# A change to a kernel

A Trainium2 kernel in raw Bass. Each change is traced through the code before it is run; then its result is given, and at the end why.

## The inputs

From the reference program:

~~~python
D_MODEL = 1024
BATCH = 1
SEQ = 256
DEPTH = 2
PL_DIM = 256
N_EVEN = (DEPTH + 1) // 2
N_ODD = DEPTH // 2
CONV_A_WIDTH = D_MODEL
CONV_A_KERNEL = 3
GDN_HEADS = 8
GDN_HEAD_DIM = 128
GDN_WIDTH = GDN_HEADS * GDN_HEAD_DIM
GDN_CONV_KERNEL = 4
GDN_CHUNK = 64
HGRN_HEAD_DIM = 128
HGRN_WIDTH = 2 * D_MODEL
HGRN_HEADS = HGRN_WIDTH // HGRN_HEAD_DIM
HGRN_CHUNK = 32
EVEN_IN = 4 * CONV_A_WIDTH + 4 * GDN_WIDTH + 2 * GDN_HEADS
EVEN_MIX = CONV_A_WIDTH + GDN_WIDTH
ODD_IN = 4 * HGRN_WIDTH
ODD_MIX = HGRN_WIDTH
DEEPNORM_ALPHA = (2.0 * DEPTH) ** 0.25
DEEPNORM_BETA = (8.0 * DEPTH) ** -0.25
NORM_EPS = 1e-5
DEPTH_2 = 1
N_MIXERS = 3
RMS_EPS = 1e-6
BLOCK = 128
NEG = -1e30
SWA_HEAD_DIM = 64
SWA_HEADS = D_MODEL // SWA_HEAD_DIM
SWA_KV_HEADS = SWA_HEADS // 8
SWA_GROUP = SWA_HEADS // SWA_KV_HEADS
WINDOW = 128
SB_HEAD_DIM = 64
SB_HEADS = D_MODEL // SB_HEAD_DIM
RET_QK_DIM = 256
RET_HEADS = D_MODEL // RET_QK_DIM
RET_V_DIM = 2 * RET_QK_DIM
D_FF = 4 * D_MODEL
def setup_inputs(seed=0):
    out = dict(first_inputs(seed))
    for name, value in second_inputs(seed + 1).items():
        if name != "x":
            out[name + "_2"] = value
    return out
def setup_inputs(seed=0):
    import zlib
    import numpy as np
    out = dict(_drawn_inputs(seed))
    spreads = {}
    factors = {'gdn_norm_g': 8.0,
     'lower_bounds': 8.0,
     'hgrn_norm_g': 8.0,
     'attn_norm_2': 6.432,
     'mlp_norm_2': 9.416,
     'final_norm_2': 8.113,
     'swa_sinks_2': 8.0}
    for name, (base, spread) in spreads.items():
        noise = np.random.default_rng([zlib.crc32(name.encode()), seed]).standard_normal(out[name].shape)
        drawn = base * np.exp(spread * noise) if base else spread * noise
        out[name] = __import__('jax').numpy.asarray(drawn.astype(out[name].dtype))
    for name, factor in factors.items():
        out[name] = (out[name] * factor).astype(out[name].dtype)
    return out
~~~

## The kernel

This version passes the check below. Parts that the changes do not touch are left out, as marked.

~~~python
from contextlib import ExitStack
import concourse.bass as bass
from concourse import mybir
F32 = mybir.dt.float32
F32R = mybir.dt.float32r
I32 = mybir.dt.int32
ALU = mybir.AluOpType
ACT = mybir.ActivationFunctionType
AX_X = mybir.AxisListType.X
P = 128
T = 256
NT = T // P
D = 1024
KT = D // P
COLS = 512
RAWK = 4
SPLK = 2
# ... lines 18 to 23 stand in the diff
AD = 64
ALPHA = 4.0 ** 0.25
EPS = 1e-5
RMS_EPS = 1e-6
LEVELS = [1, 2, 4, 8, 16, 32, 64]
STACK_A = 96
CONV_A, LB, LNG, LNB, ATTN, MLPN, GDNG, HGRNG, STACK_B = 0, 24, 56, 72, 88, 96, 104, 105, 106
C_ID, C_UPTO, C_AFTER, C_ONES = 0, P, 2 * P, 3 * P
C_NEG = 4 * P
C_NEG1T = C_NEG + len(LEVELS) * P
C_PICK = C_NEG1T + P
C_DIST = C_PICK + 3 * 192 + P // 2
C_ALL = C_DIST + 3 * P
# ... lines 37 to 39 left out
GD_PARTS = ("gd_k", "gd_q", "gd_v", "gd_z")
GD_COLUMNS = {"gd_q": 0, "gd_k": 1, "gd_v": 2, "gd_z": 3}
HG_PARTS = ("hg_f", "hg_q", "hg_v", "hg_z")
# ... lines 43 to 46 left out
FIRST_YA = 4 * GH
FIRST_OUT = FIRST_YA + 4 * KT
GD_STEPS = FIRST_OUT + SKEW
def load_list():
# ... lines 51 to 55 left out
    out = [(name, pair, 0, 0) for pair in range(GH // 2) for name in GD_PARTS]
    out += chunks("hcbz", 0, KT) + out_projection("out_even")
    out += [("pl", 0, 0, 0)] + chunks("gate", 0, 2)
    out += [(name, pair, 0, 0) for pair in range(HH // 2) for name in HG_PARTS] + out_projection("out_odd")
    out += [("pl", 1, 0, 0)] + chunks("gate", 2, 2)
# ... lines 61 to 64 left out
LOADS = load_list()
SPLITS = 2 * len(LOADS)
FIRST_SPLIT = {}
UNITS_DONE = {}
for _n, (_name, _i, _g, _half) in enumerate(LOADS):
# ... lines 70 to 75 stand in the diff
for _i in range(HH // 2):
    UNITS_DONE[("qf", _i)] = UNITS_DONE[("hg_q", _i)]
    UNITS_DONE[("vz", _i)] = UNITS_DONE[("hg_z", _i)]
GROUPS = [("x_t", 0), ("x_t", 1)] + [(name, p) for p in range(GH // 2) for name in ("gd_kq", "gd_vz")] + [("hcbz", j) for j in range(KT)]
# ... lines 80 to 91 left out
TURNED = {g: i + 1 for i, g in enumerate(g for g in GROUPS if g not in UNITS_DONE)}
# ... lines 93 to 95 left out
GDN_AT = {GDN_FIRST[half] + n: (half, s) for half in range(2) for s, n in enumerate(GDN_BEHIND)}
# ... lines 97 to 104 left out
def part_count(layer, first, second):
    return 4 * layer + 2 * first + second + 1
def build(nc, a, consts, out):
    with ExitStack() as ctx:
        def sem(name):
            return ctx.enter_context(nc.semaphore(name))
        def sb(name, shape, dt=F32, stack=ctx):
            return stack.enter_context(nc.sbuf_tensor(name, shape, dt))
        raw = sb("raw", [P, NRAW, SPLK * COLS])
        whi = sb("whi", [P, NSPL, SPLK * COLS], F32R)
        wlo = sb("wlo", [P, NSPL, SPLK * COLS], F32R)
        con = sb("con", [P, C_ALL])
# ... lines 117 to 119 left out
        xtok = sb("xtok", [P, NT, D])
# ... lines 121 to 134 left out
        after = con[:, C_AFTER:C_AFTER + P]
# ... lines 136 to 141 left out
        with ExitStack() as ph:
# ... lines 143 to 147 left out
            tail_w = sb("tail_w", [P, KT, 16], stack=ph)
            tail_hi = sb("tail_hi", [P, KT, 16], F32R, stack=ph)
            tail_lo = sb("tail_lo", [P, KT, 16], F32R, stack=ph)
            gate_rows = sb("gate_rows", [P, 2, GH], stack=ph)
            gt = sb("gt", [P, 9, NT, GH], stack=ph)
            kn = sb("kn", [P, 4, NT, GH], stack=ph)
            GAF = sb("GAF", [P, 2, 4 * P], stack=ph)
# ... lines 155 to 164 left out
            stA = GAF[0:STACK_A, 0, 0:P]
# ... lines 166 to 177 left out
        zt = sb("zt", [P, NT, D])
        gb = sb("gb", [P, 2, D])
        eg = sb("eg", [P, 2, COLS])
# ... lines 181 to 203 left out
        SB = [low_banks[:, 0:512], low_banks[:, 512:1024]]
        SB += [ctx.enter_context(nc.psum_tensor(f"bank{i}", [P, 512], F32)) for i in (2, 3)]
        raw_ready = [sem(f"raw_ready{i}") for i in range(NRAW)]
# ... lines 207 to 212 stand in the diff
        consts_loaded = sem("consts_loaded")
        stacks_loaded = sem("stacks_loaded")
        tail_loaded = sem("tail_loaded")
        taps_loaded = sem("taps_loaded")
        rows_loaded = sem("rows_loaded")
# ... lines 218 to 223 left out
        tail_split = sem("tail_split")
        tail_low = sem("tail_low")
# ... lines 226 to 322 left out
        def unit_slot(u):
            return raw[:, u % NRAW, :]
        def weights(c, part):
            name, i, g, half = c
            k0 = (g * KT + half * RAWK + part * SPLK) * P
            def rows(w, n=SPLK):
                return w[k0:k0 + n * P, :].rearrange("(k p) c -> p k c", p=P)
            def wide(w):
                return w[part * RAWK * P:(part + 1) * RAWK * P, :].rearrange("(k p) c -> p k c", p=P)
            if name in GD_COLUMNS:
                first = (4 + GD_COLUMNS[name]) * D + i * 2 * P
                return wide(a["w_in_even"][0][:, first:first + 2 * P])
            if name == "hcbz":
                return rows(a["w_in_even"][0][:, 0:4 * D]).rearrange("p k (s c) -> p k s c", s=4)[:, :, :, i * P:(i + 1) * P]
            if name in HG_COLUMNS:
                first = HG_COLUMNS[name] * 2 * D + i * 2 * P
                return wide(a["w_in_odd"][0][:, first:first + 2 * P])
            if name == "pl":
                return a["w_pl"][i][part * P:(part + 1) * P, :].rearrange("(k p) c -> p k c", p=P)
# ... lines 342 to 345 left out
            return rows(w[:, col * COLS:(col + 1) * COLS])
        ready_at = []
        total = [0] * NRAW
        for u in range(SPLITS):
            total[u % NRAW] += 16 * {"kv_att": 6, "hcbz": 2}.get(LOADS[u // 2][0], 1)
            ready_at.append(total[u % NRAW])
# ... lines 352 to 356 left out
        @block.sync
        def _(sp):
            def load_x(c):
# ... lines 360 to 378 stand in the diff
                    w = a["swa_w_qkv_2"][0][k0:k0 + SPLK * P, AH * AD:AH * AD + 2 * P]
                    w = w.rearrange("(k p) c -> p k c", p=P)
                    d = dst.rearrange("p (k c) -> p k c", k=SPLK)
                    for j in range(4):
                        sp.dma_start(d[:, :, j * AD:(j + 1) * AD], w[:, :, (j // 2) * AD:(j // 2 + 1) * AD]).then_inc(raw_ready[slot], 16)
                    for r in range(2):
                        sp.dma_start(d[:, :, (2 + r) * P:(3 + r) * P], w[:, :, P:2 * P]).then_inc(raw_ready[slot], 16)
                elif c[0] == "hcbz":
                    d, w = dst.rearrange("p (k s c) -> p k s c", k=SPLK, s=4), weights(c, part)
                    for k in range(SPLK):
                        sp.dma_start(d[:, k], w[:, k]).then_inc(raw_ready[slot], 16)
                else:
                    w = weights(c, part)
                    sp.dma_start(dst.rearrange("p (k c) -> p k c", k=w.shape[1]), w).then_inc(raw_ready[slot], 16)
            for i in range(NT):
                sp.wait_ge(final_done, 2 * i + 1)
                sp.dma_start(out[0, i * P:(i + 1) * P, 0:COLS], zt[:, i, 0:COLS]).then_inc(stored, 16)
        @block.gpsimd
        def _(pool):
            def scales(t):
# ... lines 399 to 401 left out
                pool.tensor_tensor(dg[:, t % 2, :].rearrange("p (u c) -> p u c", u=4), ident.unsqueeze(1).broadcast_to([P, 4, P]),
                                   rsum[:, t % 2, :].unsqueeze(2).broadcast_to([P, 4, P]), ALU.mult).then_inc(att_scale, 1)
            for u in range(SPLITS):
                pool.wait_ge(hi_done, u + 1)
# ... lines 406 to 411 stand in the diff
                pool.tensor_tensor(wlo[:, slot, first:2 * half], unit_slot(u)[:, first:2 * half], whi[:, slot, first:2 * half].bitcast(F32),
                                   ALU.subtract).then_inc(lo_done, 1)
                beside = u - FIRST_SPLIT[("q_att", 1, 0)] - AHEAD
# ... lines 415 to 420 left out
        def _(pe):
# ... lines 422 to 430 left out
            def unit_ready(u=None):
# ... lines 432 to 434 left out
                pe.wait_ge(lo_done, u + 1)
                slot = u % NSPL
                return (whi[:, slot, :].rearrange("p (k c) -> p k c", k=SPLK), wlo[:, slot, :].rearrange("p (k c) -> p k c", k=SPLK))
            def feature_unit(name, i, q, xh, xl, tiles=4):
# ... lines 439 to 442 left out
                for kk in range(SPLK):
                    k = q * SPLK + kk
# ... lines 445 to 461 left out
            def transposes(name, first, src, source_ready, counts, halves=range(2)):
                for c in halves:
                    pe.wait_ge(source_ready, counts[c])
                    group_start(name, first + c)
                    bank = pair_of(name, first + c)
                    for b in range(2):
                        for j in range(2):
                            for t in range(NT):
                                k = 4 * c + 2 * b + j
                                last = pe.transpose(bank[b][:, j * T + t * P:j * T + (t + 1) * P], src[:, t, k * P:(k + 1) * P], ident)
                    last.then_inc(turned, 1)
# ... lines 473 to 493 left out
            def layer_tail(layer):
# ... lines 495 to 511 left out
                for k in range(2):
                    wh, wl = unit_ready(first + 16 + k)
                    for t in range(NT):
                        tok = slice(t * P, (t + 1) * P)
                        for c in range(2):
                            cols = slice(c * COLS, (c + 1) * COLS)
# ... lines 518 to 537 left out
            def p_transposes(layer):
                pe.wait_ge(p_loaded, 16 * (layer + 1))
                for k in range(2):
                    for t in range(NT):
                        last = pe.transpose(SB[0][:, k * T + t * P:k * T + (t + 1) * P], ptk[:, t, k * P:(k + 1) * P], ident)
# ... lines 543 to 549 stand in the diff
                    last = three(SB[1][0:16, 0:T], (tail_hi[:, k, :], tail_lo[:, k, :]), (x_hi[:, k, :], x_lo[:, k, :]),
                                 start=(k == 0), stop=(k == KT - 1))
                last.then_inc(tail_out, 1)
# ... lines 553 to 557 left out
            def wide_unit(half, bank, xh, xl, tokens_out=False, u=None):
                if u is None:
                    u = at["unit"]
                    at["unit"] += 1
                pe.wait_ge(lo_done, u + 1)
# ... lines 563 to 568 stand in the diff
                            ops = (xh[:, k, cols], xl[:, k, cols]), (wh[:, kk, :], wl[:, kk, :])
                        else:
                            ops = (wh[:, kk, cols], wl[:, kk, cols]), (xh[:, k, :], xl[:, k, :])
# ... lines 572 to 585 stand in the diff
                    for t in range(NT):
                        last = pe.matmul(bank[:, 2 * i + t:2 * i + t + 1], cv[:, 0, i * T + t * P:i * T + (t + 1) * P], ones[:, 0:1],
                                         start=True, stop=True)
                last.then_inc(k_sums, 1)
            def gate_sums_of():
                pe.wait_ge(gates_ready, 1)
                pe.matmul(SB[3][:, 0:GH], after, gt[:, 5, 0, :], start=True, stop=True)
                pe.matmul(SB[3][:, GH:2 * GH], upto, gt[:, 5, 1, :], start=True, stop=True).then_inc(gate_sums, 1)
# ... lines 594 to 597 left out
            def gdn(half, s):
                for g in range(2):
                    if (s, g) not in PE_STEPS:
                        continue
                    A, B = SB[2 * g], SB[2 * g + 1]
                    tok = slice(g * P, (g + 1) * P)
# ... lines 604 to 682 left out
            for n in range(GD_STEPS):
                if n < FIRST_YA:
                    gd_dense(n)
                elif n < FIRST_OUT:
# ... lines 687 to 702 stand in the diff
                if n in GDN_AT:
                    gdn(*GDN_AT[n])
            layer_tail(0)
            def tokens_of(buf, par, i, t):
                return buf[:, par, i * T + t * P:i * T + (t + 1) * P]
            def hg_dense(g):
                p, part, half = g // 8, HG_PARTS[g // 2 % 4], g % 2
                group = "qf" if part in ("hg_f", "hg_q") else "vz"
# ... lines 711 to 715 left out
                last = wide_unit(half, pair_of(group, p)[1 if part in ("hg_f", "hg_z") else 0], x_hi, x_lo, part == "hg_v",
                                 u=FIRST_SPLIT[("hg_f", 0, 0)] + g)
# ... lines 718 to 817 left out
            for t in range(11):
                if t < 8:
# ... lines 820 to 825 left out
                    for j in range(2):
                        part = slice(j * AD, (j + 1) * AD)
# ... lines 828 to 848 left out
                if t >= 3:
# ... lines 850 to 854 left out
                    for j in range(2):
                        part = slice(j * AD, (j + 1) * AD)
# ... lines 857 to 893 left out
        def _(act):
# ... lines 895 to 899 left out
            def settle(sem_):
                raised[id(sem_)] = raised.get(id(sem_), 0) + 1
                act.wait_ge(sem_, raised[id(sem_)])
            def tables(name):
                if at.get("tables") != name:
                    at["tables"] = name
                    act.preload_act_table_set(name)
            def split_until(end):
                while at["unit"] < min(end, SPLITS):
                    u = at["unit"]
                    act.wait_ge(raw_ready[u % NRAW], ready_at[u])
                    if u >= NSPL:
                        act.wait_ge(split_used, u - NSPL + 1)
                        act.wait_ge(lo_done, u - NSPL + 1)
                    act.activation(whi[:, u % NSPL, :], unit_slot(u), ACT.Copy).then_inc(hi_done, 1)
                    at["unit"] += 1
            def group_ready(name, i):
                if (name, i) in UNITS_DONE:
                    act.wait_ge(split_used, UNITS_DONE[(name, i)])
                else:
                    act.wait_ge(turned, TURNED[(name, i)])
            def take_hi(src, hi, base, parts=range(4)):
                for b in parts:
                    act.wait_ge(xf_done, base + b + 1)
                    act.activation(hi[:, 2 * b:2 * b + 2, :], src[:, b % 2, :].rearrange("p (k t) -> p k t", k=2), ACT.Copy).then_inc(xhi_done, 1)
                    settle(xhi_done)
            def take_p(layer):
                act.wait_ge(p_t, layer + 1)
                act.activation(p_hi[:, :, :], SB[0][:, :].rearrange("p (k t) -> p k t", k=2), ACT.Copy).then_inc(p_hi_done, 1)
                settle(p_hi_done)
            def load_rows(layer):
                act.dma_start(ptk[:, :, :], a["p"][layer, 0].rearrange("(t p) c -> p t c", p=P)).then_inc(p_loaded, 16)
                act.dma_start(gb[:, 0, :], a["ln_g"][layer:layer + 1, :].broadcast_to([P, D])).then_inc(norm_rows, 16)
                act.dma_start(gb[:, 1, :], a["ln_b"][layer:layer + 1, :].broadcast_to([P, D])).then_inc(norm_rows, 16)
            def rstd(n, eps):
                tables(LOG_TABLES)
                act.wait_ge(mean_done, n + 1)
# ... lines 937 to 955 stand in the diff
                    SB[1][:, T:T + 32].rearrange("p (t s h) -> p t s h", t=2, s=2), ACT.Copy).then_inc(tail_copied, 1)
                settle(tail_copied)
                link(act.activation(gt[:, 2, :, :], gt[:, 0, :, :], ACT.Tanh, scale=0.5))
                tables(LOG_TABLES)
                act.wait_ge(rows_loaded, 32)
                act.activation(gate_rows[:, 0, :], gate_rows[:, 0, :], ACT.Exp).then_inc(gates_tanh, 1)
# ... lines 962 to 967 left out
            PART = {"k": (0, GH, 0), "q": (1, 0, 1), "v": (2, 2 * GH, 0)}
            def conv_taps(p, part):
                si, col, b = PART[part]
                group_ready("gd_" + part, p)
                bank = pair_of("gd_vz" if part == "v" else "gd_kq", p)[b]
                if p == 0 and part == "k":
                    act.wait_ge(cols_taken, 1)
                if p > 0 and part == "k":
                    act.wait_ge(k_sums, p)
                for i in range(2):
                    w = 3 * 24 + GD_COLUMNS["gd_" + part] * GH + 2 * p + i
                    cols = slice(i * T, (i + 1) * T)
                    act.activation(cv[:, si, cols], bank[:, cols], ACT.Identity, scale=colA[:, w:w + 1]).then_inc(conv_tap, 1)
                    settle(conv_tap)
            def conv_gate(p, part):
                si = PART[part][0]
                act.wait_ge(conv_done, 2 * (3 * p + si) + 2)
                dst = {"k": kT, "q": qT, "v": vT}[part][:, 2 * p:2 * p + 2, :]
# ... lines 986 to 1002 left out
            def gdn(half, s):
# ... lines 1004 to 1028 left out
                if s == 20:
                    for g in range(2):
                        act.wait_ge(gdn_vector, dve_step(half, 20, g))
                        hh = 4 * half + 2 * g
                        act.activation(yb_hi[:, hh:hh + 2, :], VB[:, g, :].rearrange("p (h t) -> p h t", h=2), ACT.Copy).then_inc(gdn_hi, 1)
                        settle(gdn_hi)
            def ya(j):
# ... lines 1036 to 1039 left out
                act.activation(hs[:, :], bank[0][:, 0:T], ACT.Copy).then_inc(h_copied, 1)
# ... lines 1041 to 1043 left out
            def ya_first(j):
# ... lines 1045 to 1047 left out
                w = CONV_A + 2 * 8 + j
                act.activation(yf[:, :], pair_of("hcbz", j)[0][:, T:2 * T], ACT.Identity, scale=colB[:, w:w + 1]).then_inc(ya_tap, 1)
                settle(ya_tap)
            def ya_high(j):
                act.wait_ge(ya_done, j + 1)
# ... lines 1053 to 1059 stand in the diff
                        conv_taps(p, "k")
                    if r == 4:
                        conv_gate(p, "k")
# ... lines 1063 to 1067 left out
                        conv_gate(p, "v")
                        gain(p)
                if n == 8:
# ... lines 1071 to 1081 stand in the diff
                    if r == 4:
                        ya(j)
                    if r == 5:
# ... lines 1085 to 1090 left out
                if n + 1 in GDN_FIRST:
                    tables(LOG_TABLES)
                    if n + 1 == GDN_FIRST[0]:
                        act.wait_ge(gate_sums, 1)
                        act.activation(gt[:, 6, :, :], SB[3][:, 0:2 * GH].rearrange("p (t h) -> p t h", t=2), ACT.Exp).then_inc(gate_exp, 1)
# ... lines 1096 to 1113 left out
            def ln_high(layer, t):
                for c in range(2):
                    act.wait_ge(ln_turned, part_count(layer, t, c))
                    act.activation(ya_hi[:, 4 * c:4 * c + 4, t * P:(t + 1) * P], pair_of(OUT[layer], c)[t][:, :].rearrange("p (k t) -> p k t", k=4),
                        ACT.Copy).then_inc(ln_hi, 1)
                    settle(ln_hi)
            def gate_at(layer, c, t):
# ... lines 1121 to 1123 left out
                else:
                    act.wait_ge(split_used, FIRST_SPLIT[("gate", 2 * layer + c, 0)] + 4)
# ... lines 1126 to 1129 left out
            def x2_high(layer, c, t):
                act.wait_ge(x2_turned, part_count(layer, c, t))
                bank, tok = pair_of(OUT[layer], c)[t], slice(t * P, (t + 1) * P)
                if layer == 0:
                    act.activation(x_hi[:, 4 * c:4 * c + 4, tok], bank[:, :].rearrange("p (k t) -> p k t", k=4), ACT.Copy).then_inc(x2_hi, 1)
# ... lines 1135 to 1185 left out
            def hg_move(p, n):
# ... lines 1187 to 1190 left out
                act.activation(ranked(p, n + 1)[:, :, :, 0:s], hw[:, n % 2, :].rearrange("p (m b c) -> p m b c", b=2, c=8 * s)[:, :, :, 0:s],
                               ACT.Copy).then_inc(hg_moved, 1)
                settle(hg_moved)
            def hg_value(p):
# ... lines 1195 to 1197 left out
                act.activation(vtok[:, p % 2, :], pair_of("vz", p)[0][:, :], ACT.Copy).then_inc(hg_v, 1)
# ... lines 1199 to 1219 left out
            def hg_high(p):
                act.wait_ge(hg_y, p + 1)
                hi = (ya_hi, yb_hi)[p // 4]
                act.activation(hi[:, 2 * (p % 4):2 * (p % 4) + 2, :], SB[3][:, :].rearrange("p (h t) -> p h t", h=2), ACT.Copy).then_inc(hg_hi, 1)
# ... lines 1224 to 1253 left out
            act.dma_start(sink_row[:, :], a["swa_sinks_2"][0:1, :].broadcast_to([P, AH])).then_inc(sinks_loaded, 16)
            act.dma_start(gb[:, 0, :], a["final_norm_2"].rearrange("(o n) -> o n", o=1).broadcast_to([P, D])).then_inc(norm_rows, 16)
            split_until(FIRST_SPLIT[("q_att", 1, 0)] + AHEAD)
            for t in range(11):
                if t < 4:
                    split_until(FIRST_SPLIT[("q_att", 1, 0)] + t + 1 + AHEAD)
                if t < 8:
# ... lines 1261 to 1263 left out
                    for r in range(4):
                        head, tile = r % 2, r // 2
                        part = lg[:, t % 3, 3 * head * P + tile * T:3 * head * P + T + tile * P]
                        act.activation(part, part, ACT.Exp, bias=st_att[:, t % 2, 1, r:r + 1], accum_out=st_att[:, t % 2, 3, r:r + 1]).then_inc(act_chain, 1)
# ... lines 1268 to 1270 left out
                if 2 <= t < 10:
# ... lines 1272 to 1275 left out
                    act.activation(pt[:, t % 2, 4 * P:6 * P], SB[3][:, 0:2 * P], ACT.Copy).then_inc(att_pt, 1)
                    settle(att_pt)
                if t >= 3:
                    act.wait_ge(att_o, t - 2)
                    act.activation(ya_hi[:, t - 3, :], SB[(t - 3) % 2][:, 0:T], ACT.Copy).then_inc(att_hi, 1)
# ... lines 1281 to 1284 left out
            for c in range(8):
                split_until(FIRST_SPLIT[("up", c, 0)] + 4 + AHEAD)
                bank = pair_of("up", c)
                for b in range(2):
                    act.wait_ge(relu_done, 2 * c + b + 1)
                    link(act.activation(bank[b][:, :], bank[b][:, :], ACT.Square))
                    act.activation(act_tiles(c)[0][:, 2 * b:2 * b + 2, :], bank[b][:, :].rearrange("p (k t) -> p k t", k=2), ACT.Copy).then_inc(a_hi_done, 1)
# ... lines 1292 to 1299 left out
            act.dma_start(out[0, 0:P, COLS:D], zt[:, 0, COLS:D]).then_inc(stored, 16)
            act.wait_ge(final_done, 4)
            act.dma_start(out[0, P:T, COLS:D], zt[:, 1, COLS:D]).then_inc(stored, 16)
            act.wait_ge(stored, 64)
        @block.vector
        def _(vec):
# ... lines 1306 to 1309 left out
            def settle(sem_):
                raised[id(sem_)] = raised.get(id(sem_), 0) + 1
                vec.wait_ge(sem_, raised[id(sem_)])
            def group_ready(name, i):
                if (name, i) in UNITS_DONE:
                    vec.wait_ge(split_used, UNITS_DONE[(name, i)])
# ... lines 1316 to 1319 left out
            def take(name, first, src, hi, lo, base, gain=None, offset=None, parts=range(4)):
                def low(b):
                    vec.wait_ge(xhi_done, base + b + 1)
                    vec.tensor_tensor(lo[:, 2 * b:2 * b + 2, :], src[:, b % 2, :].rearrange("p (k t) -> p k t", k=2),
                        hi[:, 2 * b:2 * b + 2, :].bitcast(F32), ALU.subtract).then_inc(x_ready, 1)
                    settle(x_ready)
                for b in parts:
# ... lines 1327 to 1343 left out
                    if half == 1:
                        free(name, first + c)
                    if b > parts[0]:
# ... lines 1347 to 1356 stand in the diff
            def gates():
                vec.wait_ge(tail_copied, 1)
                vec.wait_ge(rows_loaded, 32)
                link(vec.tensor_tensor(gt[:, 1, :, :], gt[:, 1, :, :], gate_rows[:, 1, :].unsqueeze(1).broadcast_to([P, NT, GH]), ALU.add))
# ... lines 1361 to 1367 left out
                vec.scalar_tensor_tensor(gt[:, 5, :, :], gt[:, 5, :, :], -1.0,
                    gate_rows[:, 0, :].unsqueeze(1).broadcast_to([P, NT, GH]), ALU.mult, ALU.mult).then_inc(gates_ready, 1)
                settle(gates_ready)
            def heads(g, row, half):
                return gt[:, row, g, 4 * half:4 * half + 4].unsqueeze(2).broadcast_to([P, 4, P])
            def four(ap):
                return ap.rearrange("p (u c) -> p u c", u=4)
            def all4(m):
                return m.unsqueeze(1).broadcast_to([P, 4, P])
# ... lines 1377 to 1379 left out
            def bound_parts():
                l0, l1 = colB[:, LB:LB + HH], colB[:, LB + HH:LB + 2 * HH]
                link(vec.tensor_tensor(lbc[:, 2, :], l0, l1, ALU.max))
                link(vec.tensor_tensor(lbc[:, 0, :], l0, lbc[:, 2, :], ALU.subtract))
                vec.tensor_tensor(lbc[:, 1, :], l1, lbc[:, 2, :], ALU.subtract).then_inc(lb_diff, 1)
# ... lines 1385 to 1417 left out
            def gdn(half, s):
                for g in range(2):
# ... lines 1420 to 1476 left out
                    elif s == 19:
# ... lines 1478 to 1481 left out
                        vec.scalar_tensor_tensor(o_gated[g].rearrange("p (h t) -> p h t", h=2), A[:, :].rearrange("p (h t) -> p h t", h=2),
                            colB[:, GDNG:GDNG + 1], szb[:, hh:hh + 2, :], ALU.mult, ALU.mult).then_inc(gdn_vector, 1)
# ... lines 1484 to 1488 left out
            def gdn_low(half):
                for g in range(2):
                    vec.wait_ge(gdn_hi, 2 * half + g + 1)
                    hh = 4 * half + 2 * g
                    vec.tensor_tensor(yb_lo[:, hh:hh + 2, :], VB[:, g, :].rearrange("p (h t) -> p h t", h=2),
                        yb_hi[:, hh:hh + 2, :].bitcast(F32), ALU.subtract).then_inc(gdn_ready, 1)
# ... lines 1495 to 1500 left out
            def ya_conv(j):
                vec.wait_ge(ya_tap, j + 1)
                bank = pair_of("hcbz", j)
                for back in range(1, 3):
                    w = CONV_A + (2 - back) * 8 + j
# ... lines 1506 to 1510 left out
            def ya_low(j):
                vec.wait_ge(ya_hi_done, j + 1)
                vec.tensor_tensor(ya_lo[:, j, :], pair_of("hcbz", j)[1][:, 0:T], ya_hi[:, j, :].bitcast(F32), ALU.subtract).then_inc(ya_ready, 1)
                settle(ya_ready)
# ... lines 1515 to 1527 stand in the diff
                if n == GDN_FIRST[0] + 16:
                    bound_parts()
                if n == GDN_FIRST[1] + 8:
                    bounds()
                for p in range(GH // 2):
# ... lines 1533 to 1551 left out
            def take_p(layer):
                vec.wait_ge(p_hi_done, layer + 1)
                vec.tensor_tensor(p_lo[:, :, :], SB[0][:, :].rearrange("p (k t) -> p k t", k=2), p_hi[:, :, :].bitcast(F32),
                    ALU.subtract).then_inc(p_ready, 1)
                settle(p_ready)
            def part_stats(c, i):
                link(vec.bn_stats(stats[:, i, c, :], xtok[:, i, c * COLS:(c + 1) * COLS]))
# ... lines 1559 to 1578 left out
            def out_residual(layer, t):
                for c in range(2):
                    if t == 0:
                        vec.wait_ge(out_half, 2 * layer + c + 1)
                    else:
                        vec.wait_ge(split_used, FIRST_SPLIT[(OUT[layer], 0, 0)] + 14 + 2 * c)
# ... lines 1585 to 1598 left out
            def ln_low(layer, t):
                for c in range(2):
                    vec.wait_ge(ln_hi, part_count(layer, t, c))
                    four_, tok = slice(4 * c, 4 * c + 4), slice(t * P, (t + 1) * P)
                    vec.tensor_tensor(ya_lo[:, four_, tok], pair_of(OUT[layer], c)[t][:, :].rearrange("p (k t) -> p k t", k=4),
                        ya_hi[:, four_, tok].bitcast(F32), ALU.subtract).then_inc(ln_ready, 1)
                    settle(ln_ready)
            def gated(layer, c, t):
                n = 2 * c + t
                vec.wait_ge(gate_tanh, 4 * layer + n + 1)
                vec.wait_ge(split_used, FIRST_SPLIT[("pl", layer, 0)] + 2)
# ... lines 1610 to 1679 left out
            def hg_blocks(p, n):
# ... lines 1681 to 1700 left out
                mask = pick[s].rearrange("p (m c) -> p m c", c=6 * s).unsqueeze(1).broadcast_to([P, 4, 32 // s, 6 * s])
# ... lines 1702 to 1710 left out
            def hg_halves(p):
# ... lines 1712 to 1714 left out
                k = hk[:, par, :].rearrange("p (i c) -> p i c", i=2)[:, :, 0:64]
                q = q0[:, par, :].rearrange("p (i c) -> p i c", i=2)[:, :, P + 64:T]
                link(vec.tensor_tensor(k, k, spread(f[:, :, 0, 1], 64), ALU.mult))
# ... lines 1718 to 1724 stand in the diff
                        vec.wait_ge(hg_sq, p + 1)
                        vec.wait_ge(hg_z, p + 1)
                        vec.scalar_tensor_tensor(yg[:, :], SB[3][:, :], colB[:, HGRNG:HGRNG + 1], szo[:, p % 2, :], ALU.mult, ALU.mult).then_inc(hg_yg, 1)
# ... lines 1728 to 1738 left out
                for p in range(HH // 2):
# ... lines 1740 to 1748 left out
                    if r == 17:
                        vec.wait_ge(hg_hi, p + 1)
                        hi, lo = ((ya_hi, ya_lo), (yb_hi, yb_lo))[p // 4]
                        tiles = slice(2 * (p % 4), 2 * (p % 4) + 2)
                        vec.tensor_tensor(lo[:, tiles, :], SB[3][:, :].rearrange("p (h t) -> p h t", h=2), hi[:, tiles, :].bitcast(F32),
                            ALU.subtract).then_inc(hg_ready, 1)
# ... lines 1755 to 1759 left out
            def queries(c):
                group_ready("q_att", c)
                bank = pair_of("q_att", c)
                for b in range(2):
                    vec.scalar_tensor_tensor(qa[:, 4 * c + 2 * b:4 * c + 2 * b + 2, :], bank[b][:, :].rearrange("p (k t) -> p k t", k=2),
                        AD ** -0.5, root[:, :].unsqueeze(1).broadcast_to([P, 2, T]), ALU.mult, ALU.mult).then_inc(att_in, 1)
# ... lines 1766 to 1772 left out
            vec.tensor_tensor(ka[:, :, :], bank[0][:, :].rearrange("p (k t) -> p k t", k=2),
                root[:, :].unsqueeze(1).broadcast_to([P, 2, T]), ALU.mult).then_inc(att_in, 1)
# ... lines 1775 to 1807 left out
            for t in range(13):
                if t >= 5:
                    r = t - 5
                    vec.wait_ge(att_hi, r + 1)
                    vec.tensor_tensor(ya_lo[:, r, :], SB[r % 2][:, 0:T], ya_hi[:, r, :].bitcast(F32), ALU.subtract).then_inc(att_ready, 1)
# ... lines 1813 to 1822 left out
            for c in range(8):
                group_ready("up", c)
                bank = pair_of("up", c)
                for b in range(2):
                    tiles = bank[b][:, :].rearrange("p (k t) -> p k t", k=2)
                    vec.scalar_tensor_tensor(tiles, tiles, 0.0, root[:, :].unsqueeze(1).broadcast_to([P, 2, T]), ALU.max, ALU.mult).then_inc(relu_done, 1)
                    settle(relu_done)
                hi, lo = act_tiles(c)
                for b in range(2):
                    vec.wait_ge(a_hi_done, 2 * c + b + 1)
                    two = slice(2 * b, 2 * b + 2)
                    vec.tensor_tensor(lo[:, two, :], bank[b][:, :].rearrange("p (k t) -> p k t", k=2), hi[:, two, :].bitcast(F32),
                        ALU.subtract).then_inc(a_ready, 1)
# ... lines 1836 to 1848 left out
            for i in range(NT):
                vec.wait_ge(rstd_done, 3 + i)
                for c in range(2):
                    cols = slice(c * COLS, (c + 1) * COLS)
                    vec.scalar_tensor_tensor(zt[:, i, cols], xtok[:, i, cols], mv[:, i, 2:3], gb[:, 0, cols], ALU.mult, ALU.mult).then_inc(final_done, 1)
# ... lines 1854 to 1882 left out
def kernel(**inputs):
# ... lines 1884 to 1895 left out
    consts = nc.dram_tensor("shape_constants_dram", table.shape, F32, kind="ExternalInput").ap()
# ... lines 1897 to 1900 left out
~~~

## The check

Each version is built for the chip and then run in the instruction-level simulator with its race detector on. The run must end, and the outputs must be finite and agree with the reference within bounds. A version can fail by a data race, a semaphore race, a deadlock, NaN or inf, wrong values, a read of memory that it has not written, or a refusal by the build. The simulator fills memory that was never written with NaN and refuses most reads of bytes that still belong to an earlier tile.

## Change 1, to the kernel above

~~~diff
--- before.py
+++ after.py
@@ -18,6 +18,7 @@
 NRAW = 6
 NSPL = 6
 AHEAD = 5
+FIRST_AHEAD = 2
 GH = 8
 HH = 16
 AH = 16
@@ -70,6 +71,8 @@
     FIRST_SPLIT.setdefault((_name, _i, _g), 2 * _n)
     if _name != "pl":
         UNITS_DONE[(_name, _i)] = 2 * _n + 2
+SWAPPED = {1: 2, 2: 1}
+UNITS_DONE[("gd_k", 0)] = 3
 for _i in range(GH // 2):
     UNITS_DONE[("gd_kq", _i)] = UNITS_DONE[("gd_q", _i)]
     UNITS_DONE[("gd_vz", _i)] = UNITS_DONE[("gd_z", _i)]
@@ -207,6 +210,7 @@
         pair_free = [sem("pair_free0"), sem("pair_free1")]
         hi_done = sem("hi_done")
         lo_done = sem("lo_done")
+        first_low = sem("first_low")
         split_used = sem("split_used")
         turned = sem("turned")
         x_loaded = [sem("x_loaded0"), sem("x_loaded1")]
@@ -360,19 +364,31 @@
                 cols = slice(c * COLS, (c + 1) * COLS)
                 for i in range(NT):
                     sp.dma_start(xtok[:, i, cols], a["x"][0, i * P:(i + 1) * P, cols]).then_inc(x_loaded[c], 16)
+            stacks = ((CONV_A, "conv_a_w"), (LB, "lower_bounds"), (LNG, "ln_g"), (LNB, "ln_b"), (ATTN, "attn_norm_2"),
+                      (MLPN, "mlp_norm_2"), (GDNG, "gdn_norm_g"), (HGRNG, "hgrn_norm_g"))
             load_x(0)
             for u in range(SPLITS):
-                c, part, slot = LOADS[u // 2], u % 2, u % NRAW
-                if u == 1:
+                slot, v = u % NRAW, SWAPPED.get(u, u)
+                c, part = LOADS[v // 2], v % 2
+                if u == 2:
                     load_x(1)
+                if u == 3:
+                    sp.dma_start(stA, a["conv_b_w"][0].rearrange("k (t p) -> (k t) p", p=P)).then_inc(taps_loaded, 16)
+                if u == 5:
+                    sp.dma_start(con[:, C_UPTO:C_NEG], consts[:, C_UPTO:C_NEG]).then_inc(consts_loaded, 16)
+                if u >= NRAW:
+                    sp.wait_ge(lo_done, u - NRAW + 1)
                 if u == NRAW:
-                    for row, name in ((CONV_A, "conv_a_w"), (LB, "lower_bounds"), (LNG, "ln_g"), (LNB, "ln_b"), (ATTN, "attn_norm_2"),
-                                      (MLPN, "mlp_norm_2"), (GDNG, "gdn_norm_g"), (HGRNG, "hgrn_norm_g")):
+                    sp.wait_ge(first_low, 1)
+                if u == 9:
+                    sp.dma_start(tail_w[:, :, :], a["w_in_even"][0][:, 8 * D:8 * D + 16].rearrange("(k p) c -> p k c", p=P)).then_inc(tail_loaded, 16)
+                    for i, name in enumerate(("a_log", "dt_bias")):
+                        sp.dma_start(gate_rows[:, i, :], a[name][0:1, :].broadcast_to([P, GH])).then_inc(rows_loaded, 16)
+                if 10 <= u < 14:
+                    for row, name in stacks[2 * (u - 10):2 * (u - 9)]:
                         src = a[name][0] if name == "conv_a_w" else a[name]
                         src = src.rearrange("k (t p) -> (k t) p", p=P)
                         sp.dma_start(GAF[row:row + src.shape[0], 1, 0:P], src).then_inc(stacks_loaded, 16)
-                if u >= NRAW:
-                    sp.wait_ge(lo_done, u - NRAW + 1)
                 dst = raw[:, slot, :]
                 if c[0] == "kv_att":
                     k0 = (c[3] * RAWK + part * SPLK) * P
@@ -406,6 +422,10 @@
                 if u >= NSPL:
                     pool.wait_ge(split_used, u - NSPL + 1)
                 slot, half = u % NSPL, SPLK * COLS // 2
+                if u == 0:
+                    pool.tensor_tensor(wlo[:, slot, 0:half], unit_slot(u)[:, 0:half], whi[:, slot, 0:half].bitcast(F32),
+                                       ALU.subtract).then_inc(lo_done, 1)
+                    continue
                 first = half if u < FIRST_SPLIT[("up", 0, 0)] else 0
                 if first:
                     pool.tensor_tensor(wlo[:, slot, 0:half], unit_slot(u)[:, 0:half], whi[:, slot, 0:half].bitcast(F32), ALU.subtract)
@@ -543,7 +563,6 @@
                 last.then_inc(p_t, 1)
             pe.wait_ge(consts_loaded, 16)
             transposes("x_t", 0, xtok, x_loaded[0], [32, 32], range(1))
-            transposes("x_t", 0, xtok, x_loaded[1], [32, 32], range(1, 2))
             def tail():
                 pe.wait_ge(tail_low, 1)
                 for k in range(KT):
@@ -563,6 +582,9 @@
                 wh, wl = [w[:, u % NSPL, :].rearrange("p (k c) -> p k c", k=4) for w in (whi, wlo)]
                 for kk in range(4):
                     k = 4 * half + kk
+                    if u == 0 and kk == 2:
+                        pe.wait_ge(first_low, 1)
+                        transposes("x_t", 0, xtok, x_loaded[1], [32, 32], range(1, 2))
                     for j in range(2):
                         cols = slice(j * P, (j + 1) * P)
                         if tokens_out:
@@ -572,14 +594,17 @@
                         last = three(bank[:, j * T:(j + 1) * T], *ops, start=(k == 0 and j == 0), stop=(k == KT - 1))
                 return last
             def gd_dense(n):
-                p, part, half = n // 8, GD_PARTS[n // 2 % 4], n % 2
+                m = SWAPPED.get(n, n)
+                p, part, half = m // 8, GD_PARTS[m // 2 % 4], m % 2
                 group = "gd_kq" if part in ("gd_k", "gd_q") else "gd_vz"
                 if n % 4 == 0:
                     group_start(group, p)
-                if n < 2:
+                if n < 4:
                     pe.wait_ge(x_ready, 2 * half + 2)
                 wide_unit(half, pair_of(group, p)[1 if part in ("gd_q", "gd_z") else 0], x_hi, x_lo).then_inc(split_used, 1)
             def k_sums_of(p):
+                if p == 0:
+                    pe.wait_ge(consts_loaded, 32)
                 pe.wait_ge(k_squares, p + 1)
                 bank = pair_of("gd_kq", p)[0]
                 for i in range(2):
@@ -687,16 +712,17 @@
                     dense_feature("hcbz", (n - FIRST_YA) // 4, n % 4, x_hi, x_lo)
                 else:
                     out_unit("out_even", n - FIRST_OUT)
-                if n == 1:
+                if n == 2:
                     pe.wait_ge(taps_loaded, 16)
                     pe.transpose(SB[0][:, 0:STACK_A], stA, ident[0:STACK_A, 0:STACK_A]).then_inc(stack_t, 1)
-                if n == 3:
+                if n == 8:
                     tail()
-                if n == 6:
+                if n == 11:
                     tail_turn()
-                if n == 11:
+                if n == 13:
                     pe.wait_ge(stacks_loaded, 128)
                     pe.transpose(SB[2][:, 0:STACK_B], stB, ident[0:STACK_B, 0:STACK_B]).then_inc(stack_t, 1)
+                if n == 14:
                     gate_sums_of()
                 if n < FIRST_YA and n % 8 == 5:
                     k_sums_of(n // 8)
@@ -937,19 +963,12 @@
                 link(act.activation(mv[:, :, 2:3], mv[:, :, 1:2], ACT.Ln, bias=eps))
                 act.activation(mv[:, :, 2:3], mv[:, :, 2:3], ACT.Exp, scale=-0.5).then_inc(rstd_done, 1)
                 settle(rstd_done)
-            act.dma_start(con[:, 0:C_NEG], consts[:, 0:C_NEG]).then_inc(consts_loaded, 16)
-            act.dma_start(tail_w[:, :, :], a["w_in_even"][0][:, 8 * D:8 * D + 16].rearrange("(k p) c -> p k c", p=P)).then_inc(tail_loaded, 16)
-            act.dma_start(stA, a["conv_b_w"][0].rearrange("k (t p) -> (k t) p", p=P)).then_inc(taps_loaded, 16)
-            act.dma_start(gate_rows[:, 0, :], a["a_log"][0:1, :].broadcast_to([P, GH])).then_inc(rows_loaded, 16)
-            act.dma_start(gate_rows[:, 1, :], a["dt_bias"][0:1, :].broadcast_to([P, GH])).then_inc(rows_loaded, 16)
+            act.dma_start(con[:, 0:C_UPTO], consts[:, 0:C_UPTO]).then_inc(consts_loaded, 16)
             tables(SILU_TABLES)
             take_hi(xf0, x_hi, 0, range(2))
-            split_until(1)
+            split_until(2)
             take_hi(xf0, x_hi, 0, range(2, 4))
-            split_until(AHEAD)
-            act.wait_ge(tail_loaded, 16)
-            act.activation(tail_hi[:, :, :], tail_w[:, :, :], ACT.Copy).then_inc(tail_split, 1)
-            settle(tail_split)
+            split_until(FIRST_AHEAD + 1)
             def gates():
                 act.wait_ge(tail_turned, 1)
                 act.activation(gt[:, 0:2, :, :].rearrange("p s t h -> p t s h"),
@@ -1053,7 +1072,7 @@
                 act.activation(ya_hi[:, j, :], pair_of("hcbz", j)[1][:, 0:T], ACT.Copy).then_inc(ya_hi_done, 1)
                 settle(ya_hi_done)
             for n in range(GD_STEPS):
-                split_until(min(n + 1 + AHEAD, FIRST_SPLIT[("pl", 0, 0)]))
+                split_until(min(n + 1 + min(AHEAD, max(FIRST_AHEAD, n - 8)), FIRST_SPLIT[("pl", 0, 0)]))
                 for p in range(GH // 2):
                     r = n - 8 * p
                     if r == 2:
@@ -1071,11 +1090,15 @@
                     act.dma_start(con[:, C_NEG:C_PICK], consts[:, C_NEG:C_PICK]).then_inc(consts_loaded, 16)
                 if n == 40:
                     act.dma_start(con[:, C_PICK:], consts[:, C_PICK:]).then_inc(consts_loaded, 16)
-                if n == 4:
+                if n == 7:
+                    act.wait_ge(tail_loaded, 16)
+                    act.activation(tail_hi[:, :, :], tail_w[:, :, :], ACT.Copy).then_inc(tail_split, 1)
+                    settle(tail_split)
+                if n == 9:
                     act.wait_ge(tail_out, 1)
                     act.activation(hs[0:16, :], SB[1][0:16, 0:T], ACT.Copy).then_inc(tail_rows, 1)
                     settle(tail_rows)
-                if n == 7:
+                if n == 12:
                     gates()
                 for j in range(KT):
                     r = n - FIRST_YA - 4 * j
@@ -1347,10 +1370,11 @@
                         low(b - 1)
                 low(parts[-1])
             take("x_t", 0, xf0, x_hi, x_lo, 0, parts=range(2))
+            vec.wait_ge(hi_done, 1)
+            second = slice(SPLK * COLS // 2, SPLK * COLS)
+            vec.tensor_tensor(wlo[:, 0, second], unit_slot(0)[:, second], whi[:, 0, second].bitcast(F32), ALU.subtract).then_inc(first_low, 1)
+            settle(first_low)
             take("x_t", 0, xf0, x_hi, x_lo, 0, parts=range(2, 4))
-            vec.wait_ge(tail_split, 1)
-            vec.tensor_tensor(tail_lo[:, :, :], tail_w[:, :, :], tail_hi[:, :, :].bitcast(F32), ALU.subtract).then_inc(tail_low, 1)
-            settle(tail_low)
             vec.wait_ge(stack_t, 1)
             vec.tensor_copy(colA[:, :], SB[0][:, 0:STACK_A]).then_inc(cols_taken, 1)
             settle(cols_taken)
@@ -1515,13 +1539,18 @@
                 free("hcbz", j)
             for n in range(GD_STEPS):
                 if n == GDN_FIRST[0]:
-                    vec.wait_ge(consts_loaded, 32)
+                    vec.wait_ge(consts_loaded, 48)
                 if n == 7:
+                    vec.wait_ge(tail_split, 1)
+                    vec.tensor_tensor(tail_lo[:, :, :], tail_w[:, :, :], tail_hi[:, :, :].bitcast(F32), ALU.subtract).then_inc(tail_low, 1)
+                    settle(tail_low)
+                if n == 12:
                     gates()
-                if n == 12:
+                if n == 14:
                     vec.wait_ge(stack_t, 2)
                     vec.tensor_copy(colB[:, :], SB[2][:, 0:STACK_B]).then_inc(cols_taken, 1)
                     settle(cols_taken)
+                    vec.wait_ge(consts_loaded, 32)
                     gate_products(0)
                 if n == GDN_FIRST[0] + 8:
                     gate_products(1)
@@ -1718,7 +1747,7 @@
                 link(vec.tensor_tensor(q, q, spread(f[:, :, 1, 0], 64), ALU.mult), hg_ranked)
                 o = AA[:, par, :].rearrange("p (u c) -> p u c", u=4)[:, :, 64:P]
                 link(vec.copy_predicated(o, pick_half.unsqueeze(1).broadcast_to([P, 4, 64]), SB[0][:, 0:256].rearrange("p (u c) -> p u c", u=4)), hg_picked)
-            vec.wait_ge(consts_loaded, 48)
+            vec.wait_ge(consts_loaded, 64)
             for g in range(HG_STEPS):
                 for p in range(HH // 2):
                     if g - 8 * p == 14:
~~~

### Trace

1. Hunks in diff order.
- Constants: `FIRST_AHEAD = 2`; `SWAPPED = {1: 2, 2: 1}`; `UNITS_DONE[("gd_k", 0)] = 3`; new semaphore `first_low`.
- Sync engine: swapped load order. Loads of `stA`, of `con[:, C_UPTO:C_NEG]` (on `consts_loaded`), of `tail_w` and of `gate_rows` move here. Stack loads are spread over u = 10 to 13. New wait on `first_low`.
- GpSimd: u = 0 subtracts only the first half of `wlo`.
- PE: the second half of the x transposes moves inside unit 0. Dense order is swapped. `k_sums_of(0)` waits for `consts_loaded` 32. The stack, tail and gate steps move to later n.
- Activation: only `con[:, 0:C_UPTO]` is loaded at the start. Split lookahead is altered, and `tail_hi` moves to n = 7.
- Vector: second half of `wlo` slot 0, `tail_lo` at n = 7, moved gates and products, `consts_loaded` thresholds 48, 32 and 64.

2. Swapped units. u = 1 takes v = 2, so `LOADS[1]` (`gd_q`), part 0. u = 2 takes v = 1, so `gd_k` part 1. PE takes n = 1 as m = 2 (`gd_q`, half 0) and n = 2 as m = 1 (`gd_k`, half 1). Slots hold the matching weights. Are the waits right? x tiles 0 to 3 need `x_ready` 2, and half 1 needs 4; `2 * half + 2` under `if n < 4` gives 2, 2, 4, 4. `gd_k` finishes after the third unit (3) and `gd_q` after the fourth (4). `gd_k` and `gd_q` accumulate in different banks of the pair, so a start in one does not clear the other. This closes.

3. Slot 0 split between two engines. GpSimd writes `wlo[:, 0, 0:512]` and raises `lo_done` to 1; Vector writes columns 512 to 1023 and raises `first_low`. PE unit 0 waits for `lo_done` 1, reads kk = 0, 1 (columns 0 to 511), then `if u == 0 and kk == 2: pe.wait_ge(first_low, 1)`. Could raw slot 0 be refilled under Vector's read? At u = 6 the sync engine waits for `lo_done` 1 and `first_low` 1. Could `whi` slot 0 be rewritten? Activation at u = 6 waits for `split_used` 1, which PE raises after its own wait on `first_low`. Closed.

4. Early chain: is there a cycle? Vector finishes parts 0 and 1, waits for `hi_done` 1, and raises `first_low`. Activation does `take_hi` for parts 0 and 1, then `split_until(2)`, with no need of PE's second transposes. PE does kk = 0, 1, then transposes half 1; Activation then takes parts 2 and 3. `x_t` 1 is a pair other than the one of the open `gd_kq` group, if pairs alternate as the two `pair_free` semaphores suggest; `pair_of` is left out. No cycle appears.

5. Tail chain. The sync engine issues `tail_w` at u = 9 after `lo_done` 4. Activation at n = 7 splits up to 7+1+2 = 10 units, whose last (u = 9) needs `split_used` 4, then waits for `tail_loaded` 16. Vector at n = 7 makes `tail_lo`; PE at n = 8 runs `tail()`; Activation at n = 9 reads `SB[1]`; PE at n = 11 turns it; Activation and Vector do gates at n = 12; PE at n = 14 sums. Activation at n = 12 splits to 12+1+4 = 17, needing `split_used` 11, met after PE n = 10. Stacks: u = 13 needs `lo_done` 8, and PE waits for 128 at n = 13. No cycle shows in the printed lines.

6. The count on `consts_loaded`. Who increments it?
- Activation first: `act.dma_start(con[:, 0:C_UPTO], ...).then_inc(consts_loaded, 16)`.
- Sync engine: `if u == 5: sp.dma_start(con[:, C_UPTO:C_NEG], ...).then_inc(consts_loaded, 16)`.
- Activation at n = 8 and n = 40: 16 each.
The waits are PE for 16 before the first transposes, PE for 32 in `k_sums_of(0)`, Vector for 32 at n = 14, then 48 and 64.

7. Is PE's wait for 16 met only by the identity load? PE needs `ident`, in `con[:, 0:P]`, for `transposes("x_t", 0, ...)`. On the sync engine, what holds back u = 5? `load_x(0)`, u = 0 to 4 and `load_x(1)` are plain issues; the first wait is under `if u >= NRAW`, with NRAW = 6. So the UPTO load is issued with no wait at all, on another queue than the identity load. Both may be in flight before PE's wait is met.

8. Does issue time protect it? The sync engine issues several loads before u = 5, so the identity load will probably land first. The Trainium skill's DMA page says otherwise about order: nothing orders DMAs across engines, and two DMAs in flight that share a semaphore can fill each other's count, as each adds up to 16 in pieces. A count of 16 may be all of UPTO, or a mix, with identity bytes unwritten. The wait can be met by either increment. The former code had one load (`con[:, 0:C_NEG]`) for this wait, with the next issued by Activation at n = 8, long after PE had passed it. This suspicion does not close.

9. The wait for 32. PE waits for it in `k_sums_of(0)`, after dense unit 5. Can Activation's n = 8 load be issued before PE passes? At n = 8, `split_until(11)` needs `split_used` 5, raised before `k_sums_of(0)`; printed waits such as `k_squares` run the other way, and `act.wait_ge(k_sums, p)` first binds at p = 1, n = 10. So, unless a left-out line holds that load back, identity 16 plus the NEG load's 16 could reach 32 without UPTO, and `ones` would be unwritten. Some Activation lines between are left out, so this stays a doubt. The waits for 48 and 64 need no separate test.

10. Other shared counts. `rows_loaded` is waited for at its full 32 and `stacks_loaded` at its full 128, so mixed order is harmless there. `taps_loaded` and `tail_loaded` have one DMA each.

11. Weighing. Data placement, slots and the chain of waits hold where they are printed. The fault is `pe.wait_ge(consts_loaded, 16)`, PE's first printed wait, which two unordered DMAs on the Activation and sync queues can satisfy. It is present on every schedule as an unordered pair of increments, even when the values turn out right, and it precedes the similar wait for 32. The unordered read of `ident` is its consequence. The forecast is a semaphore race on `consts_loaded`.

Verdict before the run: it fails with a semaphore race (chance of passing: 10 in 100).

### Result

The version failed with a semaphore race.

~~~text
SemaphoreRace: SP (I-62) increments semaphore 115:consts_loaded from 16 to 32 and is not ordered after PE (I-1660)'s wait for it >= 16, which can be met by Activation (I-8637) (incremented it to 16) and also by this update: on hardware the wait may pass after either.
~~~

## Trying a fix

Step 7 found it. SP (I-62) is the unguarded u == 5 load; PE (I-1660) is the wait for 16 meant for Activation's identity load (I-8637). A separate semaphore keeps that load early; step 9's wait for 32 and Vector's thresholds follow.

~~~diff
--- before.py
+++ after.py
@@ -212,4 +212,5 @@
         lo_done = sem("lo_done")
         first_low = sem("first_low")
+        masks_loaded = sem("masks_loaded")
         split_used = sem("split_used")
         turned = sem("turned")
@@ -376,5 +377,5 @@
                     sp.dma_start(stA, a["conv_b_w"][0].rearrange("k (t p) -> (k t) p", p=P)).then_inc(taps_loaded, 16)
                 if u == 5:
-                    sp.dma_start(con[:, C_UPTO:C_NEG], consts[:, C_UPTO:C_NEG]).then_inc(consts_loaded, 16)
+                    sp.dma_start(con[:, C_UPTO:C_NEG], consts[:, C_UPTO:C_NEG]).then_inc(masks_loaded, 16)
                 if u >= NRAW:
                     sp.wait_ge(lo_done, u - NRAW + 1)
@@ -605,5 +606,5 @@
             def k_sums_of(p):
                 if p == 0:
-                    pe.wait_ge(consts_loaded, 32)
+                    pe.wait_ge(masks_loaded, 16)
                 pe.wait_ge(k_squares, p + 1)
                 bank = pair_of("gd_kq", p)[0]
@@ -1540,5 +1541,5 @@
             for n in range(GD_STEPS):
                 if n == GDN_FIRST[0]:
-                    vec.wait_ge(consts_loaded, 48)
+                    vec.wait_ge(consts_loaded, 32)
                 if n == 7:
                     vec.wait_ge(tail_split, 1)
@@ -1551,5 +1552,5 @@
                     vec.tensor_copy(colB[:, :], SB[2][:, 0:STACK_B]).then_inc(cols_taken, 1)
                     settle(cols_taken)
-                    vec.wait_ge(consts_loaded, 32)
+                    vec.wait_ge(masks_loaded, 16)
                     gate_products(0)
                 if n == GDN_FIRST[0] + 8:
@@ -1748,5 +1749,5 @@
                 o = AA[:, par, :].rearrange("p (u c) -> p u c", u=4)[:, :, 64:P]
                 link(vec.copy_predicated(o, pick_half.unsqueeze(1).broadcast_to([P, 4, 64]), SB[0][:, 0:256].rearrange("p (u c) -> p u c", u=4)), hg_picked)
-            vec.wait_ge(consts_loaded, 64)
+            vec.wait_ge(consts_loaded, 48)
             for g in range(HG_STEPS):
                 for p in range(HH // 2):
~~~

`masks_loaded` has one increment, so 16 means the C_UPTO to C_NEG columns landed. `consts_loaded` now gets 16 from each of three Activation loads, and the waits are 16, 32 and 48 as before the change. Any wait on either range in left-out lines likely keeps its old count. The risks are one more semaphore and a fault in the moved tail or gate steps that the first race hid; the printed chains close, so passing is likely. Chance of passing: 85 in 100.

The patched version passed the check.

The pass confirms that `masks_loaded` removes the race on `consts_loaded` and shows no second fault in the simulator; the patched version was not run on a chip. The patch cures the fault: SP's load keeps its early place, no order is added, and the one cost is a semaphore. The forecast's remark on waits in left-out lines was a guess. No run tested step 9's wait for 32 or Vector's changed waits alone.

## Why change 1 failed

The rule that decides the case: when several DMAs raise one semaphore, an increment that a wait did not count must be ordered after that wait or after the increments it counted. In the kernel before, one load covered `0:C_NEG`; the next came from Activation at `n == 8`, whose `split_until`, there 8 + 1 + 5 = 14, needs `split_used` 8, raised by PE after its first wait.

A chip would be exposed too: by the Trainium skill's DMA page, PE could transpose with an identity not yet loaded (not run).

The trace in hindsight. The trace's forecast was right. Steps 6 and 7 decided it, and both hold. The counts recount correctly, among them `split_until(11)` with `split_used` 5 and `split_until(17)` with 11. Step 4 rests on the left-out `pair_of`. Step 9's further doubt, NEG's 16 meeting PE's wait for 32, rests on left-out Activation lines and the message does not test it; the patched version removes it by `masks_loaded`. Step 9 set the 48 and 64 aside and did not test Vector's 32, which `masks_loaded` also replaces. The pass settles in the simulator the doubts on slot 0 and on cycles.

To carry over. When several DMAs raise one semaphore, whether from one issuing queue or from several, check for each wait on it that every increment it does not count is ordered after the wait or after the increments it does count.
